# A change to a kernel

A Trainium2 kernel in Tile for eight cores. Each change is traced through the code before it is run; then its result is given, and at the end why.

## The inputs

From the reference program:

~~~python
D_MODEL = 1024
BATCH = 1
SEQ = 1024
DEPTH = 2
HEAD_DIM = 64
EPS = 1e-6
SWA_Q_HEADS = 8
SWA_KV_HEADS = 2
SWA_GROUP = SWA_Q_HEADS // SWA_KV_HEADS
WINDOW = 128
BLOCK = 128
SWA_WIDTH = SWA_Q_HEADS * HEAD_DIM
KV_WIDTH = SWA_KV_HEADS * HEAD_DIM
SSM_WIDTH = D_MODEL // 2
SSM_GROUP_CH = 16
SSM_GROUPS = SSM_WIDTH // SSM_GROUP_CH
SSM_STATE = 64
DT_MIN = 0.001
DT_MAX = 0.1
EVEN_IN = SWA_WIDTH + 2 * KV_WIDTH + SSM_WIDTH
EVEN_MIX = SWA_WIDTH + SSM_WIDTH
SB_HEADS = D_MODEL // HEAD_DIM
SB_WIDTH = SB_HEADS * HEAD_DIM
SB_BLOCK = 128
D_FF = -(-8 * D_MODEL // (3 * 256)) * 256
N_EVEN = (DEPTH + 1) // 2
N_ODD = DEPTH // 2
kernel_name = "hybrid_swa_s5_stickbreaking_trunk"
~~~

The reference program's inputs, by name, type and shape, before any split over the cores:

~~~text
x: bfloat16 [1, 1024, 1024]
even_norm: bfloat16 [1, 1024]
even_w_in: bfloat16 [1, 1024, 1280]
q_norm: bfloat16 [1, 64]
k_norm: bfloat16 [1, 64]
sinks: bfloat16 [1, 8]
ssm_a_re: bfloat16 [1, 32, 64]
ssm_a_im: bfloat16 [1, 32, 64]
ssm_b_re: bfloat16 [1, 32, 64, 16]
ssm_b_im: bfloat16 [1, 32, 64, 16]
ssm_c_re: bfloat16 [1, 32, 16, 64]
ssm_c_im: bfloat16 [1, 32, 16, 64]
ssm_d: bfloat16 [1, 512]
ssm_log_dt: bfloat16 [1, 32]
ssm_w_glu: bfloat16 [1, 512, 512]
ssm_b_glu: bfloat16 [1, 512]
even_w_out: bfloat16 [1, 1024, 1024]
odd_norm: bfloat16 [1, 1024]
odd_w_in: bfloat16 [1, 1024, 3072]
odd_w_out: bfloat16 [1, 1024, 1024]
ffn_norm: bfloat16 [2, 1024]
ffn_w_gate: bfloat16 [2, 1024, 2816]
ffn_w_up: bfloat16 [2, 1024, 2816]
ffn_w_down: bfloat16 [2, 2816, 1024]
~~~

## The kernel

This version passes the check below. Parts that the changes do not touch are left out, as marked.

~~~python
import concourse.bass as bass
import concourse.tile as tile
from concourse import mybir
from concourse.replica_groups import get_cc_xor_peer_info
F32, BF16, I32 = mybir.dt.float32, mybir.dt.bfloat16, mybir.dt.int32
AF = mybir.ActivationFunctionType
ALU = mybir.AluOpType
AX = mybir.AxisListType
ET = mybir.EngineType
GROUPS = [list(range(8))]
P = 128
D = 1024
KB = 8
DFF = 2816
EPS = 1e-6
TWO_PI = 6.283185
RND = 12582912.0
DBG = None
def input_shard_spec():
    c8 = ("core_a", "core_b", "hbm")
    return {
        "x": (None, c8, None),
# ... lines 23 to 32 left out
def kernel(tc, ins, outs):
    nc = tc.nc
    out = outs[0]
    V, S, G, T = nc.vector, nc.scalar, nc.gpsimd, nc.tensor
    def dbg(name, ap):
        if DBG is not None:
            DBG(nc, name, ap)
    with (
        tc.sbuf_pool(name="const", bufs=1) as const,
        tc.sbuf_pool(name="wgu", bufs=4) as wgu,
        tc.sbuf_pool(name="wdn", bufs=3) as wdn,
        tc.sbuf_pool(name="keep", bufs=1) as keep,
    ):
        psum = tc.psum_pool(name="ps", bufs=8)
        ps = psum.__enter__()
        pid = nc.sync.partition_id()
        def bank(name):
            return ps.tile([P, 512], F32, name=name, tag="b")
        def bank16(name):
            return ps.tile([P, 1024], BF16, name=name, tag="b")
        history = []
        def load(dst, src, after=()):
            d = nc.sync.dma_start(out=dst, in_=src)
            for x in (*history[-3:-2], *after):
                if x is not None:
                    tc.add_manual_dep(d.ins, x.ins.name, mybir.DependencyInfo(mybir.DependencyClass.Sync, mybir.DependencyReason.DATA))
            history.append(d)
        def ffn_tiles(l):
            wgv = ins["ffn_w_gate"][l].rearrange("(k p) n -> p k n", p=P)
            wuv = ins["ffn_w_up"][l].rearrange("(k p) n -> p k n", p=P)
            wdv = ins["ffn_w_down"][l].rearrange("(k p) n -> p k n", p=P)
            gu, dn, todo = [], [], []
            for j in range(6):
                w = 512 if j < 5 else 256
                t = wgu.tile([P, 2, KB, 512], BF16, name=f"gu{l}_{j}", tag="gu")
                for i, src in enumerate((wgv, wuv)):
                    for kh in range(2):
                        todo.append((t[:, i, 4 * kh : 4 * kh + 4, 0:w], src[:, 4 * kh : 4 * kh + 4, 512 * j : 512 * j + w]))
                gu.append(t)
                pool = wdn if l == 0 or j < 3 else wdx
                t = pool.tile([P, 4, D], BF16, name=f"dn{l}_{j}", tag="dn")
                for kh in range(0, w // P, 2):
                    todo.append((t[:, kh : kh + 2, :], wdv[:, 4 * j + kh : 4 * j + kh + 2, :]))
                dn.append(t)
            return gu, dn, todo
        ph1 = tc.sbuf_pool(name="ph1", bufs=1)
        p1 = ph1.__enter__()
        wg = p1.tile([P, 4, 512], BF16, name="wg")
        wo = p1.tile([P, 8, D], BF16, name="wo")
        gu0, dn0, todo0 = ffn_tiles(0)
        mix0 = tc.sbuf_pool(name="mix0", bufs=1)
        m0 = mix0.__enter__()
        f32t = lambda nm, shp, tag=None: m0.tile(shp, F32, name=nm, tag=tag or nm)
        b16t = lambda nm, shp, tag=None: m0.tile(shp, BF16, name=nm, tag=tag or nm)
# ... lines 87 to 92 left out
        yr = keep.tile([P, 512], BF16, name="yr")
        orr = keep.tile([P, 512], BF16, name="orr")
        ro = keep.tile([P, 8, P], BF16, name="ro")
        xo = keep.tile([P, D], BF16, name="xo")
        prj = tc.sbuf_pool(name="prj", bufs=1)
        mp = prj.__enter__()
        win = mp.tile([P, KB, 1280], BF16, name="win")
        xh = mp.tile([P, KB, P], BF16, name="xh")
        xl = mp.tile([P, KB, P], BF16, name="xl")
        order = tc.manual_schedule(engines={ET.PE, ET.Activation, ET.DVE, ET.Pool, ET.SP})
        order.__enter__()
        bc = lambda ap, shape: ap.to_broadcast(shape)
        rows_a = b16t("rows_a", [P, P])
# ... lines 106 to 114 left out
        rows_n = const.tile([24, P], BF16, name="rows_n")
# ... lines 116 to 120 left out
        wv = ins["even_w_in"][0].rearrange("(k p) n -> p k n", p=P)
        dma = nc.sync.dma_start
        first = [
            lambda: dma(out=rows_a[32:34, :], in_=ins["ssm_a_re"][0].rearrange("(j g) n -> j (g n)", g=2)),
# ... lines 125 to 132 left out
        S.dma_start(out=rows_g[:], in_=ins["even_norm"][0].rearrange("(k p) -> k p", p=P))
        S.dma_start(out=dt_in[:], in_=ins["ssm_log_dt"][0].rearrange("(j g) -> j g", g=2))
        for k in range(KB):
            dma(out=win[:, k, :], in_=wv[:, k, :])
            if k < len(first):
                first[k]()
        dma(out=gq[:], in_=ins["q_norm"][:, :].to_broadcast([P, 64]))
# ... lines 140 to 144 left out
        for _ in range(3):
            load(*todo0.pop(0))
        ident = const.tile([P, P], BF16, name="ident")
        G.memset(ident[:], 1.0)
        G.affine_select(out=ident[:], in_=ident[:], pattern=[[-1, P]], compare_op=ALU.is_equal, fill=0.0, base=0, channel_multiplier=1)
        m05 = const.tile([P, 10], F32, name="m05")
        V.memset(m05[:], -0.5)
        halfpi = const.tile([P, 1], F32, name="halfpi")
        V.memset(halfpi[:], TWO_PI / 4)
        cnt_i = m0.tile([P, 145], I32, name="cnt_i")
# ... lines 155 to 158 left out
        G.tensor_copy(out=cnt[:], in_=cnt_i[:])
        mask = b16t("mask", [P, 2, 256])
        NEG = -1e30
        G.memset(mask[:], 0.0)
        G.memset(mask[:, 1, 0:P], NEG)
        G.affine_select(out=mask[:, 0, 0:P], in_=mask[:, 0, 0:P], pattern=[[1, P]], compare_op=ALU.is_gt, fill=NEG, base=0, channel_multiplier=-1)
# ... lines 165 to 171 left out
        V.memset(h[:], 0.0)
        def rsqrt(v, y, t, ss, scale, filler=()):
            filler = list(filler)
            def fill():
                if filler:
                    filler.pop(0)()
            V.tensor_scalar(out=v, in0=ss, scalar1=scale, scalar2=EPS, op0=ALU.mult, op1=ALU.add)
            fill()
            V.tensor_scalar(out=y.bitcast(I32), in0=v.bitcast(I32), scalar1=-0.5, scalar2=1597463007.0, op0=ALU.mult, op1=ALU.add)
            fill()
            for _ in range(2):
                V.tensor_tensor(out=t, in0=y, in1=y, op=ALU.mult)
                fill()
                V.scalar_tensor_tensor(out=t, in0=t, scalar=-0.5, in1=v, op0=ALU.mult, op1=ALU.mult)
                fill()
                V.scalar_tensor_tensor(out=y, in0=t, scalar=1.5, in1=y, op0=ALU.add, op1=ALU.mult)
                fill()
            for f in filler:
                f()
        def rpow(out, ss, n, count):
            G.tensor_scalar(out=out, in0=ss, scalar1=count * EPS, scalar2=None, op0=ALU.add)
            G.tensor_tensor(out=out, in0=out, in1=m05[:, 0:n], op=ALU.pow)
# ... lines 194 to 197 left out
        G.tensor_scalar(out=rx[:], in0=rx[:], scalar1=32.0, scalar2=None, op0=ALU.mult)
# ... lines 199 to 203 left out
        V.tensor_copy(out=rows_a[0:2, :].rearrange("j (g n) -> j g n", g=2), in_=bc(dt_in[:].unsqueeze(2), [2, 2, 64]))
        V.tensor_copy(out=gev[:], in_=gp_[:, 0:8])
        def x_split(hf, ks_):
            for k in ks_:
                V.scalar_tensor_tensor(out=xl[:, k, :], in0=tpx[:, k * P : k * P + P], scalar=gev[:, k : k + 1], in1=xh[:, k, :], op0=ALU.mult, op1=ALU.subtract)
        def x_high(hf):
            V.tensor_tensor(out=xh[:, 4 * hf : 4 * hf + 4, :], in0=tpx[:, 512 * hf : 512 * hf + 512].rearrange("p (k t) -> p k t", k=4), in1=bc(gev[:, 4 * hf : 4 * hf + 4].unsqueeze(2), [P, 4, P]), op=ALU.mult)
        pu_, pk_, pq_ = bank("pu_"), bank("pk_"), bank("pq_")
        def project(k):
            st, sp = k == 0, k == KB - 1
            T.matmul(pk_[:, 0:256], lhsT=xh[:, k, :], rhs=win[:, k, 512:768], start=st, stop=False)
            T.matmul(pu_[:], lhsT=xh[:, k, :], rhs=win[:, k, 768:1280], start=st, stop=sp)
            T.matmul(pq_[:], lhsT=xh[:, k, :], rhs=win[:, k, 0:512], start=st, stop=False)
            T.matmul(pk_[:, 0:P], lhsT=xl[:, k, :], rhs=win[:, k, 512:640], start=False, stop=sp)
            T.matmul(pq_[:], lhsT=xl[:, k, :], rhs=win[:, k, 0:512], start=False, stop=sp)
# ... lines 219 to 221 left out
        V.tensor_copy(out=rows_a[96:100, :].rearrange("g (s p) -> g s p", s=8), in_=bc(d_in[:].unsqueeze(1), [4, 8, 16]))
# ... lines 223 to 229 left out
        V.tensor_copy(out=smv[:], in_=smp[:, 0:P])
# ... lines 231 to 235 left out
        G.tensor_tensor(out=fr[:], in0=ai, in1=dt_[:], op=ALU.mult)
        G.tensor_scalar(out=fr[:], in0=fr[:], scalar1=0.15915494309189535, scalar2=None, op0=ALU.mult)
        G.tensor_tensor(out=ex[:], in0=ar, in1=dt_[:], op=ALU.mult)
        NT_ = 145
# ... lines 240 to 250 left out
        G.tensor_tensor(out=gqk[:], in0=gq[:], in1=gk[:], op=ALU.mult)
        G.tensor_scalar(out=gqk[:], in0=gqk[:], scalar1=0.125, scalar2=None, op0=ALU.mult)
        V.tensor_scalar(out=r1[:], in0=tt[:], scalar1=RND, scalar2=-RND, op0=ALU.add, op1=ALU.add)
        V.tensor_tensor(out=tt[:], in0=tt[:], in1=r1[:], op=ALU.subtract)
        V.tensor_scalar(out=r1[:], in0=tt[:], scalar1=0.25, scalar2=RND, op0=ALU.add, op1=ALU.add)
        V.scalar_tensor_tensor(out=r1[:], in0=r1[:], scalar=-RND, in1=tt[:], op0=ALU.add, op1=ALU.subtract)
# ... lines 257 to 259 left out
        warm = f32t("warm", [P, 1])
        S.activation(warm[:], m05[:, 0:1], AF.Exp)
        den, t2, lm1, wr, wi = [f32t(n, [P, 2]) for n in ("den", "t2", "lm1", "wr", "wi")]
        V.tensor_tensor(out=den[:], in0=ar, in1=ar, op=ALU.mult)
        V.tensor_tensor(out=t2[:], in0=ai, in1=ai, op=ALU.mult)
        V.tensor_tensor(out=den[:], in0=den[:], in1=t2[:], op=ALU.add)
        V.reciprocal(out=den[:], in_=den[:])
# ... lines 267 to 275 left out
        V.tensor_copy(out=c_re[:], in_=cpv[:, :, 0:16])
        V.tensor_copy(out=c_im[:], in_=cpv[:, :, 32:48])
        lr, li = f32t("lr", [P, 2, 17]), f32t("li", [P, 2, 17])
        V.tensor_tensor(out=li[:], in0=mg[:], in1=sn[:, :, 0:17], op=ALU.mult)
        V.tensor_tensor(out=lr[:], in0=mg[:], in1=cs[:, :, 0:17], op=ALU.mult)
# ... lines 281 to 284 left out
        G.tensor_scalar(out=cni[:], in0=c_im[:], scalar1=-1.0, scalar2=None, op0=ALU.mult)
# ... lines 286 to 288 left out
        V.tensor_tensor(out=wb[:], in0=l1i, in1=ai, op=ALU.mult)
        V.tensor_tensor(out=wi[:], in0=l1i, in1=ar, op=ALU.mult)
        V.tensor_scalar(out=lm1[:], in0=l1r, scalar1=-1.0, scalar2=None, op0=ALU.add)
        V.tensor_tensor(out=wr[:], in0=lm1[:], in1=ar, op=ALU.mult)
        V.tensor_tensor(out=wa[:], in0=lm1[:], in1=ai, op=ALU.mult)
        V.tensor_tensor(out=wr[:], in0=wr[:], in1=wb[:], op=ALU.add)
        V.tensor_tensor(out=wi[:], in0=wi[:], in1=wa[:], op=ALU.subtract)
        V.tensor_tensor(out=wr[:], in0=wr[:], in1=den[:], op=ALU.mult)
        V.tensor_tensor(out=wi[:], in0=wi[:], in1=den[:], op=ALU.mult)
        def cmul(nm, xr, xi, yr, yi, shp, eng, outr, outi, conj=None):
            a, b, c, d = [m0.tile(shp, F32, name=nm + e, tag=f"cm{e}_{shp[1]}_{eng is G}")[:] for e in "abcd"]
            step = lambda o, p, q, op: (lambda: eng.tensor_tensor(out=o, in0=p, in1=q, op=op))
            return [
                step(a, xr, yr, ALU.mult), step(b, xi, yi, ALU.mult), step(c, xr, yi if conj is None else conj, ALU.mult),
                step(outr, a, b, ALU.subtract), step(d, xi, yr, ALU.mult), step(outi, c, d, ALU.add if conj is None else ALU.subtract),
            ]
# ... lines 305 to 334 left out
        ks = b16t("ks", [P, 2, 2, 2, 64])
# ... lines 336 to 342 left out
        S.copy(out=qs[:, :, 0, :], in_=pqv)
        for f in wrev[0]:
            f()
        V.tensor_reduce(out=sks[:], in_=sqk[:], axis=AX.X, op=ALU.add)
        rsqrt(fv[:], fk[:], ft[:], sks[:], 1.0 / 64, filler=wrev[1])
        V.tensor_scalar(out=fk[:], in0=fk[:], scalar1=rx[:], scalar2=None, op0=ALU.mult)
# ... lines 349 to 352 left out
        V.tensor_tensor(out=qs[:, :, 1, :], in0=pqv, in1=qs[:, :, 0, :], op=ALU.subtract)
        for d2 in range(2):
            V.tensor_tensor(out=ks[:, :, 1, d2, :], in0=kn[:], in1=ks[:, :, 0, 0, :], op=ALU.subtract)
        V.tensor_reduce(out=sqs[:], in_=sq[:], axis=AX.X, op=ALU.add)
        cc0 = tc.collective(replica_groups=GROUPS, shared_outs=[ur[:], vb[:], qkr[:], nfq[:]], sems=2)
        cc = cc0.__enter__()
        sem_u, sem_q = cc.sems
        inc = cc.remote_dma_broadcast_einops(ur[:], usd[:], remote_sem=sem_u, rearrange="R (c s) S f -> S (R c) s f", sizes={"c": 16, "s": 8})
        inc += cc.remote_dma_broadcast_einops(vb[:], vsd[:].rearrange("p a b d -> p (a b) d"), remote_sem=sem_u, rearrange="R p S f -> S p R f")
        cc.wait_inc(sem_u, inc, acquire=[ur[:], vb[:]])
        trig_u = cc.last_trigger
        for _ in range(3):
# ... lines 365 to 375 left out
        S.copy(out=v2[:].rearrange("p a b -> p (a b)"), in_=v2p[:, 0:512])
        S.copy(out=uc[:], in_=ur[:].rearrange("p s (g q) -> p g s q", g=4))
# ... lines 378 to 382 left out
        G.tensor_scalar(out=fqd[:, :, 0], in0=fqd[:, :, 0], scalar1=rx[:], scalar2=-8.0, op0=ALU.mult, op1=ALU.mult)
        V.tensor_copy(out=qksd[:, :, 0:P], in_=qtp[:].rearrange("p (s t) -> p s t", s=8))
        S.copy(out=kts[:].rearrange("p a b -> p (a b)"), in_=ktp[:, 0:512])
        V.tensor_copy(out=qksd[:, :, P:].rearrange("p (a b) f -> p a b f", a=2), in_=bc(kts[:].unsqueeze(2), [P, 2, 4, 256]))
        inc = cc.remote_dma_broadcast_einops(qkr[:], qksd[:], remote_sem=sem_q, rearrange="R p S f -> S p R f")
        inc += cc.remote_dma_broadcast_einops(nfq[:], fqd[:], remote_sem=sem_q, rearrange="R p S f -> S p R f")
        cc.wait_inc(sem_q, inc, acquire=[qkr[:], nfq[:]])
        trig_q = cc.last_trigger
        cc0.__exit__(None, None, None)
# ... lines 392 to 398 left out
        f32a = lambda nm, shp, tag=None: ma.tile(shp, F32, name=nm, tag=tag or nm)
        b16a = lambda nm, shp, tag=None: ma.tile(shp, BF16, name=nm, tag=tag or nm)
# ... lines 401 to 406 left out
        S.copy(out=u[:].rearrange("p a b -> p (a b)"), in_=up[:, 0:512])
        xp = bank("xp")
        for ri in range(2):
            for g in range(4):
                j, r0 = g // 2, 64 * (g % 2)
                o = (2 * ri + j) * P
                T.matmul(xp[r0 : r0 + 64, o : o + P], lhsT=v2[:, 2 * j + ri, r0 : r0 + 64], rhs=u[:, g, :], start=True, stop=True)
        m1p = [bank("m1p0"), bank("m1p1")]
        for j in range(2):
            for t in range(8):
                for w, c, st in ((wrev_r, c_re, True), (wrev_i, cni, False)):
                    for g2 in range(2):
                        r0 = 64 * g2
                        T.matmul(m1p[g2][:, j * P + 16 * t : j * P + 16 * t + 16], lhsT=w[r0 : r0 + 64, j, 7 - t : 15 - t, :].rearrange("p b q -> p (b q)"), rhs=c[r0 : r0 + 64, j, :], start=st, stop=not st)
        m1 = b16a("m1", [P, 4, P])
        for g2 in range(2):
            S.copy(out=m1[:].rearrange("p (j g) t -> p g j t", g=2)[:, g2], in_=m1p[g2][:, 0:256].rearrange("p (j t) -> p j t", j=2))
        ct, st = cs[:, :, 17:145], sn[:, :, 17:145]
        xpv = xp[:].rearrange("p (r j c) -> p r j c", r=2, j=2)
        z = f32a("z", [P, 2, 2, P])
        za, zb, zc, zd = [f32a(n, [P, 2, P]) for n in ("za", "zb", "zc", "zd")]
        V.tensor_tensor(out=za[:], in0=xpv[:, 0], in1=ct, op=ALU.mult)
        V.tensor_tensor(out=zb[:], in0=xpv[:, 1], in1=st, op=ALU.mult)
        V.tensor_tensor(out=zc[:], in0=xpv[:, 1], in1=ct, op=ALU.mult)
        V.tensor_tensor(out=zd[:], in0=xpv[:, 0], in1=st, op=ALU.mult)
        V.tensor_tensor(out=z[:, 0], in0=za[:], in1=zb[:], op=ALU.add)
        V.tensor_tensor(out=z[:, 1], in0=zc[:], in1=zd[:], op=ALU.subtract)
        gs = f32a("gs", [P, 2, 2, P])
        V.tensor_tensor_scan(out=gs[:].rearrange("p a b c -> p (a b c)"), data0=m8[:].rearrange("p a c -> p (a c)"), data1=z[:].rearrange("p a b c -> p (a b c)"), initial=0.0, op0=ALU.mult, op1=ALU.add)
        nsnk = f32a("nsnk", [P, 1])
        fq = f32a("fq", [P, 8])
        G.tensor_scalar(out=nsnk[:], in0=snk[:], scalar1=-1.0, scalar2=None, op0=ALU.mult)
        G.tensor_scalar(out=fq[:], in0=nfq[:, :, 0], scalar1=-1.0, scalar2=None, op0=ALU.mult)
# ... lines 440 to 442 left out
        def scores(i):
            scs[i] = bank(f"sc{i}")
            for n in (2 * i, 2 * i + 1):
                o = scs[i][:, 256 * (n % 2) : 256 * (n % 2) + 256]
                T.matmul(o, lhsT=ident[:], rhs=mask[:, 1 if n == 0 else 0, :], start=True, stop=False)
                k0 = max(n - 1, 0)
                for e in range(2):
                    T.matmul(o[:, 256 - (n + 1 - k0) * P :], lhsT=qkr[:, n, 0:P], rhs=qkr[:, k0 : n + 1, P + e * P : 2 * P + e * P], start=False, stop=(e == 1))
        def rowmax(i):
            m = mx[:, 2 * i : 2 * i + 2]
            V.reduce_max(out=m, in_=scs[i][:].rearrange("p (n k) -> p n k", n=2), axis=AX.X)
            V.tensor_tensor(out=m, in0=m, in1=nfq[:, 2 * i : 2 * i + 2, 0], op=ALU.mult)
            V.tensor_scalar(out=m, in0=m, scalar1=nsnk[:], scalar2=None, op0=ALU.min)
        def exps(i):
            for n in (2 * i, 2 * i + 1):
                S.activation(pr[:, n, :], scs[i][:, 256 * (n % 2) : 256 * (n % 2) + 256], AF.Exp, scale=fq[:, n : n + 1], bias=mx[:, n : n + 1], accum_out=rs[:, n : n + 1])
        def denom(hf):
            h4 = slice(4 * hf, 4 * hf + 4)
            V.tensor_tensor(out=rs[:, h4], in0=rs[:, h4], in1=es[:, h4], op=ALU.add)
            V.tensor_scalar(out=rs[:, h4], in0=rs[:, h4], scalar1=0.25, scalar2=None, op0=ALU.mult)
            V.reciprocal(out=rs[:, h4], in_=rs[:, h4])
        ptps, ptts, opp = {}, {}, {}
        def pflip(i):
            ptps[i] = bank16(f"ptp{i}")
            ptts[i] = b16a(f"pt{i}", [P, 4, P])
            for n2 in range(2):
                for b in range(2):
                    T.transpose(ptps[i][:, (2 * n2 + b) * P : (2 * n2 + b + 1) * P], pr[:, 2 * i + n2, b * P : b * P + P], ident[:])
        def pcopy(i, eng):
            eng(out=ptts[i][:].rearrange("p a b -> p (a b)"), in_=ptps[i][:, 0:512])
        def pv(i):
            if i % 2 == 0:
                opp[i // 2] = bank(f"op{i // 2}")
            for n in (2 * i, 2 * i + 1):
                o = opp[i // 2][:, (n % 4) * 64 : (n % 4) * 64 + 64]
                if n > 0:
                    T.matmul(o, lhsT=ptts[i][:, 2 * (n % 2), :], rhs=vb[:, n - 1, :], start=True, stop=False)
                T.matmul(o, lhsT=ptts[i][:, 2 * (n % 2) + 1, :], rhs=vb[:, n, :], start=(n == 0), stop=True)
        def oout(hf):
            h4 = slice(4 * hf, 4 * hf + 4)
            V.tensor_tensor(out=osb[:, h4, :], in0=opp[hf][:, 0:256].rearrange("p (n d) -> p n d", n=4), in1=bc(rs[:, h4].unsqueeze(2), [P, 4, 64]), op=ALU.mult)
        scores(0)
        V.tensor_tensor(out=za[:], in0=gs[:, 0], in1=ct, op=ALU.mult)
        G.tensor_tensor(out=zc[:], in0=gs[:, 1], in1=ct, op=ALU.mult)
        V.tensor_tensor(out=zb[:], in0=gs[:, 1], in1=st, op=ALU.mult)
        V.tensor_tensor(out=zd[:], in0=gs[:, 0], in1=st, op=ALU.mult)
        V.tensor_tensor(out=h[:, 0, :, 1 : P + 1], in0=za[:], in1=zb[:], op=ALU.subtract)
        V.tensor_tensor(out=h[:, 1, :, 1 : P + 1], in0=zc[:], in1=zd[:], op=ALU.add)
        rowmax(0)
        scores(1)
        yp = [bank("yp0"), bank("yp1")]
        for j in range(2):
            for g2 in range(2):
                T.matmul(yp[g2][:, j * P : j * P + P], lhsT=u[:, 2 * j + g2, :], rhs=m1[:, 2 * j + g2, :], start=True, stop=False)
                T.matmul(yp[g2][:, j * P : j * P + P], lhsT=u[:, 2 * j + g2, :], rhs=dmat[:, 2 * j + g2, :], start=False, stop=False)
            for ri, m in enumerate((m3r, m3i)):
                for g2 in range(2):
                    r0 = 64 * g2
# ... lines 501 to 506 left out
        for g2 in range(2):
            S.activation(y2[:, g2, :], yp[g2][:, 0:256], AF.Square)
        V.tensor_scalar(out=y2[:], in0=y2[:], scalar1=0.044715, scalar2=1.0, op0=ALU.mult, op1=ALU.add)
        for g2 in range(2):
            V.tensor_tensor(out=y2[:, g2, :], in0=y2[:, g2, :], in1=yp[g2][:, 0:256], op=ALU.mult)
# ... lines 512 to 517 left out
        for g2 in range(2):
            for j in range(2):
                V.scalar_tensor_tensor(out=ysb[:, :, 32 * j + 16 * g2 : 32 * j + 16 * g2 + 16], in0=yt[:, g2, P * j : P * j + P].rearrange("p (t q) -> p t q", t=8), scalar=1.0, in1=yp[g2][:, P * j : P * j + P].rearrange("p (t q) -> p t q", t=8), op0=ALU.add, op1=ALU.mult)
        cc1 = tc.collective(replica_groups=GROUPS, shared_outs=[yr[:], orr[:]], sems=2)
        cc = cc1.__enter__()
        inc = cc.remote_dma_broadcast_einops(yr[:].rearrange("p (r f) -> p r f", r=8), ysb[:], remote_sem=cc.sems[0], rearrange="R (S c) s f -> S (c s) R f", sizes={"c": 16, "s": 8})
        cc.wait_inc(cc.sems[0], inc, acquire=[yr[:]])
        trig_y = cc.last_trigger
        rowmax(3)
        exps(3)
# ... lines 528 to 536 left out
        pflip(3)
        pcopy(3, S.copy)
        oout(0)
        pv(2)
        pv(3)
        denom(1)
        oout(1)
        inc = cc.remote_dma_broadcast_einops(orr[:].rearrange("p (r f) -> p r f", r=8), osb[:], remote_sem=cc.sems[1], rearrange="R p S f -> S p R f")
        cc.wait_inc(cc.sems[1], inc, acquire=[orr[:]])
        trig = cc.last_trigger
        cc1.__exit__(None, None, None)
        dbg("ysb", ysb[:])
        dbg("osb", osb[:])
        def all_to_all(dst, src):
            with tc.collective(replica_groups=GROUPS, shared_outs=[dst], sems=1) as cc:
                inc = cc.remote_dma_broadcast_einops(dst, src, remote_sem=cc.sems[0], rearrange="R p S f -> S p R f")
                cc.wait_inc(cc.sems[0], inc, acquire=[dst])
                return cc.last_trigger
        for _ in range(2):
            load(*todo0.pop(0), after=[trig_y])
        for t in todo0:
            load(*t, after=[trig])
        def flip4(nm, src):
            tp = bank16(nm + "p")
            dst = p1.tile([P, 4, P], BF16, name=nm)
            for k in range(4):
                T.transpose(tp[:, k * P : k * P + P], src[:, k * P : k * P + P], ident[:])
            S.copy(out=dst[:, 0:2].rearrange("p a b -> p (a b)"), in_=tp[:, 0:256])
            V.tensor_copy(out=dst[:, 2:4].rearrange("p a b -> p (a b)"), in_=tp[:, 256:512])
            return dst
        gp = bank("gp")
        T.matmul(gp[:], lhsT=ones1[:], rhs=bglu[:], start=True, stop=False)
        yT = flip4("yT", yr)
        for k in range(4):
            T.matmul(gp[:], lhsT=yT[:, k, :], rhs=wg[:, k, :], start=False, stop=(k == 3))
        th = p1.tile([P, 512], BF16, name="th")
        yg = p1.tile([P, 512], BF16, name="yg")
        for hf in range(2):
            c = slice(256 * hf, 256 * hf + 256)
            S.activation(th[:, c], gp[:, c], AF.Tanh, scale=0.25)
            V.scalar_tensor_tensor(out=yg[:, c], in0=th[:, c], scalar=1.0, in1=yr[:, c], op0=ALU.add, op1=ALU.mult)
        ygT = flip4("ygT", yg)
        xpy = [bank(f"xpy{hf}") for hf in range(2)]
        xpo = [bank(f"xpo{hf}") for hf in range(2)]
        for k in range(4):
            for hf in range(2):
                T.matmul(xpy[hf][:], lhsT=ygT[:, k, :], rhs=wo[:, 4 + k, hf * 512 : hf * 512 + 512], start=(k == 0), stop=(k == 3))
        x1 = keep.tile([P, D], F32, name="x1", tag="xa")
        x1b = keep.tile([P, D], BF16, name="x1b", tag="xb")
        oT = flip4("oT", orr)
        for hf in range(2):
            V.scalar_tensor_tensor(out=x1[:, hf * 512 : hf * 512 + 512], in0=xpy[hf][:], scalar=0.25, in1=xo[:, hf * 512 : hf * 512 + 512], op0=ALU.mult, op1=ALU.add)
        for hf in range(2):
            for k in range(4):
                T.matmul(xpo[hf][:], lhsT=oT[:, k, :], rhs=wo[:, k, hf * 512 : hf * 512 + 512], start=(k == 0), stop=(k == 3))
        for hf in range(2):
            V.scalar_tensor_tensor(out=x1b[:, hf * 512 : hf * 512 + 512], in0=xpo[hf][:], scalar=0.25, in1=x1[:, hf * 512 : hf * 512 + 512], op0=ALU.mult, op1=ALU.add)
        rnp = bank16("rnp")
        T.transpose(rnp[:, 0:24], rows_n[:], ident[0:24, 0:24])
        gn = const.tile([P, 24], F32, name="gn")
        S.copy(out=gn[:], in_=rnp[:, 0:24])
        g_ffn, g_odd = [gn[:, 0:8], gn[:, 8:16]], gn[:, 16:24]
        order.__exit__(None, None, None)
        att.__exit__(None, None, None)
        mix0.__exit__(None, None, None)
        ph1.__exit__(None, None, None)
        wdx_ = tc.sbuf_pool(name="wdx", bufs=3)
        wdx = wdx_.__enter__()
        ph2 = tc.sbuf_pool(name="ph2", bufs=1)
        p2 = ph2.__enter__()
        wo1 = p2.tile([P, 8, D], BF16, name="wo1")
        wq = p2.tile([P, KB, 384], BF16, name="wq")
        wqv = ins["odd_w_in"][0].rearrange("(k p) n -> p k n", p=P)
        wo1v = ins["odd_w_out"][0].rearrange("(r p) n -> p r n", p=P)
        for i in range(3):
            load(wq[:, :, i * P : i * P + P], wqv[:, :, bass.ds(i * D + pid * P, P)])
        def norm_t(pool, nm, xr, gain):
            jk = pool.tile([P, D], BF16, name=nm + "jk")
            s1 = pool.tile([P, 2], F32, name=nm + "s1")
            for hf in range(2):
                S.activation(jk[:, hf * 512 : hf * 512 + 512], xr[:, hf * 512 : hf * 512 + 512], AF.Square, accum_out=s1[:, hf : hf + 1])
            s2 = pool.tile([P, 1], F32, name=nm + "s2")
            G.tensor_tensor(out=s2[:], in0=s1[:, 0:1], in1=s1[:, 1:2], op=ALU.add)
            r = pool.tile([P, 1], F32, name=nm + "r")
            rpow(r[:], s2[:], 1, D)
            hn = pool.tile([P, D], BF16, name=nm + "hn")
            ht = [pool.tile([P, 2, P], BF16, name=nm + f"ht{i}") for i in range(4)]
            for i in range(4):
                V.tensor_scalar(out=hn[:, i * 256 : i * 256 + 256], in0=xr[:, i * 256 : i * 256 + 256], scalar1=r[:], scalar2=32.0, op0=ALU.mult, op1=ALU.mult)
                tp = bank16(nm + f"tp{i}")
                for k in range(2):
                    T.transpose(tp[:, k * P : k * P + P], hn[:, (2 * i + k) * P : (2 * i + k + 1) * P], ident[:])
                V.tensor_tensor(out=ht[i][:], in0=tp[:, 0:256].rearrange("p (k t) -> p k t", k=2), in1=bc(gain[:, 2 * i : 2 * i + 2].unsqueeze(2), [P, 2, P]), op=ALU.mult)
            return ht
        def ffn(l, xr, xb, gu, dn, cols, finish):
            with tc.sbuf_pool(name=f"ffn{l}", bufs=2) as fp:
                ht = []
                for i in range(2):
                    tp = bank16(f"xt{l}_{i}")
                    t = fp.tile([P, 4, P], BF16, name=f"ht{l}_{i}")
                    for k in range(4):
                        T.transpose(tp[:, k * P : k * P + P], xb[:, (4 * i + k) * P : (4 * i + k + 1) * P], ident[:])
                    for k in range(2):
                        S.activation(t[:, k, :], tp[:, k * P : k * P + P], AF.Copy, scale=g_ffn[l][:, 4 * i + k : 4 * i + k + 1])
                    V.tensor_tensor(out=t[:, 2:4, :], in0=tp[:, 256:512].rearrange("p (k t) -> p k t", k=2), in1=g_ffn[l][:, 4 * i + 2 : 4 * i + 4].unsqueeze(2).to_broadcast([P, 2, P]), op=ALU.mult)
                    ht.append(t)
                jk = fp.tile([P, D], BF16, name=f"jk{l}")
                rr = fp.tile([P, 1], F32, name=f"rr{l}")
                S.activation(jk[:], xr[:], AF.Square, accum_out=rr[:])
                rpow(rr[:], rr[:], 1, D)
                G.tensor_scalar(out=rr[:], in0=rr[:], scalar1=32.0, scalar2=None, op0=ALU.mult)
                acc = [bank(f"acc{l}_{i}") for i in range(len(cols))]
                hh, hT = {}, {}
                def up(j, between):
                    w = 512 if j < 5 else 256
                    pg, pu = bank(f"pg{l}_{j}"), bank(f"pu{l}_{j}")
                    for i, pp in enumerate((pg, pu)):
                        for k in range(KB):
                            T.matmul(pp[:, 0:w], lhsT=ht[k // 4][:, k % 4, :], rhs=gu[j][:, i, k, 0:w], start=(k == 0), stop=(k == KB - 1))
                        if i == 0 and between is not None:
                            flip(between)
                    sg = fp.tile([P, 512], F32, name=f"sg{l}_{j}", tag="sg")
                    S.activation(sg[:, 0:w], pg[:, 0:w], AF.Silu, scale=rr[:])
                    hh[j] = fp.tile([P, 512], BF16, name=f"hh{l}_{j}", tag="hh")
                    V.scalar_tensor_tensor(out=hh[j][:, 0:w], in0=pu[:, 0:w], scalar=rr[:], in1=sg[:, 0:w], op0=ALU.mult, op1=ALU.mult)
                def flip(j):
                    w = 512 if j < 5 else 256
                    tp = bank16(f"ft{l}_{j}")
                    for k in range(w // P):
                        T.transpose(tp[:, k * P : k * P + P], hh[j][:, k * P : k * P + P], ident[:])
                    hT[j] = fp.tile([P, 4, P], BF16, name=f"hT{l}_{j}", tag="hT" if len(cols) == 2 else f"hT{j}", bufs=2 if len(cols) == 2 else 1)
                    V.tensor_copy(out=hT[j][:, 0 : w // P, :].rearrange("p a b -> p (a b)"), in_=tp[:, 0:w])
                def down(j, which):
                    w = 512 if j < 5 else 256
                    for k in range(w // P):
                        for i in which:
                            a, e = cols[i]
                            T.matmul(acc[i][:, 0 : e - a], lhsT=hT[j][:, k, :], rhs=dn[j][:, k, a:e], start=(j == 0 and k == 0), stop=(j == 5 and k == w // P - 1))
                with tc.manual_schedule(engines={ET.PE}):
                    early = (0, 1) if len(cols) == 2 else (0,)
                    for j in range(6):
                        up(j, j - 1 if j else None)
                        if j > 0:
                            down(j - 1, early)
                    if len(cols) == 3:
                        down(0, (1,))
                        down(1, (1,))
                    flip(5)
                    if len(cols) == 3:
                        down(2, (1,))
                    down(5, early)
                    for i in early:
                        finish(i, acc[i])
                    if len(cols) == 3:
                        for j in range(3, 6):
                            down(j, (1,))
                        finish(1, acc[1])
                        for j in range(6):
                            down(j, (2,))
                        finish(2, acc[2])
        x2 = keep.tile([P, D], F32, name="x2")
        def fin0(hf, acc):
            V.tensor_tensor(out=x2[:, hf * 512 : hf * 512 + 512], in0=acc[:], in1=x1[:, hf * 512 : hf * 512 + 512], op=ALU.add)
        def x1_full():
            for hf in range(2):
                V.scalar_tensor_tensor(out=x1[:, hf * 512 : hf * 512 + 512], in0=xpo[hf][:], scalar=0.25, in1=x1[:, hf * 512 : hf * 512 + 512], op0=ALU.mult, op1=ALU.add)
        x1_full()
        dbg("x1", x1[:])
        ffn(0, x1, x1b, gu0, dn0, [(0, 512), (512, 1024)], fin0)
        dbg("x2", x2[:])
        mix1 = tc.sbuf_pool(name="mix1", bufs=1)
        m1_ = mix1.__enter__()
        causal = m1_.tile([P, P], BF16, name="causal")
        G.memset(causal[:], 0.0)
        G.affine_select(out=causal[:], in_=causal[:], pattern=[[-1, P]], compare_op=ALU.is_gt, fill=NEG, base=0, channel_multiplier=1)
        zeros = m1_.tile([P, 1024], BF16, name="zeros")
        G.memset(zeros[:], 0.0)
        mixh = tc.sbuf_pool(name="mixh", bufs=1)
        mh = mixh.__enter__()
        ht = norm_t(mh, "no", x2, g_odd)
        H = [mh.tile([P, 8, 2, P], BF16, name=f"H{i}") for i in range(4)]
        with tc.collective(replica_groups=GROUPS, shared_outs=[h[:] for h in H], sems=4) as cc:
            for i in range(4):
                inc = cc.remote_dma_broadcast_einops(H[i][:], ht[i][:], remote_sem=cc.sems[i], repeat="R p k t -> S p R k t")
                cc.wait_inc(cc.sems[i], inc, acquire=[H[i][:]])
            trig = cc.last_trigger
        gu1, dn1, todo1 = ffn_tiles(1)
        for i in range(4):
            load(wo1[:, 2 * i : 2 * i + 2, :], wo1v[:, 2 * i : 2 * i + 2, :], after=[trig])
        for t in todo1:
            load(*t)
        qT = m1_.tile([P, 1024], BF16, name="qT")
        kT = m1_.tile([P, 1024], BF16, name="kT")
        vv = m1_.tile([P, 8, P], BF16, name="vv")
        pp = [[bank(f"pq{i}{hf}") for hf in range(2)] for i in range(3)]
        for k in range(KB):
            hk = H[k // 2][:, :, k % 2, :]
            for i in range(2):
                for hf in range(2):
                    T.matmul(pp[i][hf][:], lhsT=wq[:, k, i * P : i * P + P], rhs=hk[:, 4 * hf : 4 * hf + 4, :], start=(k == 0), stop=(k == KB - 1))
            for r in range(8):
                T.matmul(pp[2][r // 4][:, (r % 4) * P : (r % 4) * P + P], lhsT=hk[:, r, :], rhs=wq[:, k, 2 * P : 3 * P], start=(k == 0 and r % 4 == 0), stop=(k == KB - 1 and r % 4 == 3))
        for hf in range(2):
            S.copy(out=qT[:, 512 * hf : 512 * hf + 512], in_=pp[0][hf][:])
            V.tensor_copy(out=kT[:, 512 * hf : 512 * hf + 512], in_=pp[1][hf][:])
        for hf in range(2):
            V.tensor_copy(out=vv[:, 4 * hf : 4 * hf + 4, :].rearrange("p a b -> p (a b)"), in_=pp[2][hf][:])
        mixh.__exit__(None, None, None)
        psum.__exit__(None, None, None)
        mixs = tc.sbuf_pool(name="mixs", bufs=3)
        ms = mixs.__enter__()
        psz = tc.psum_pool(name="psz", bufs=2)
        pz = psz.__enter__()
        so = m1_.tile([P, 8, P], BF16, name="so")
        cum = [ms.tile([P, 1025], F32, name=f"cum{i}", tag=f"cum{i}", bufs=1) for i in range(3)]
        for c in cum:
            G.memset(c[:, 1024:1025], 1.0)
        items = [(qb, h_) for qb in (1, 3, 5, 7, 6, 4, 2, 0) for h_ in range(2)]
        sg, wt, wT, po = {}, {}, {}, {}
        def logits(i):
            qb, h_ = items[i]
            r0, n = 64 * h_, (qb + 1) * P
            zp = pz.tile([P, 1024], F32, name=f"zp{i}", tag="zp")
            for a in range(0, n, 512):
                e = min(a + 512, n)
                T.matmul(zp[:, a:e], lhsT=qT[r0 : r0 + 64, qb * P : n], rhs=kT[r0 : r0 + 64, a:e], start=True, stop=(e < n))
            T.matmul(zp[:, n - P : n], lhsT=ident[:], rhs=causal[:], start=False, stop=True)
            sg[i] = ms.tile([P, 1024], F32, name=f"sg{i}", tag="sg")
            S.activation(sg[i][:, 0:n], zp[:, 0:n], AF.Sigmoid, scale=-0.125)
        def scan(i):
            n = (items[i][0] + 1) * P
            c = cum[i % 3]
            V.tensor_tensor_scan(out=c[:, 1024 - n : 1024][:, ::-1], data0=sg[i][:, 0:n][:, ::-1], data1=zeros[:, 0:n], initial=1.0, op0=ALU.mult, op1=ALU.add)
            wt[i] = ms.tile([P, 1024], BF16, name=f"wt{i}", tag="wt")
            G.tensor_tensor(out=wt[i][:, 0:n], in0=c[:, 1025 - n : 1025], in1=c[:, 1024 - n : 1024], op=ALU.subtract)
        def turn(i):
            n = (items[i][0] + 1) * P
            tp = pz.tile([P, 1024], BF16, name=f"tp{i}", tag="tp")
            for a in range(0, n, P):
                T.transpose(tp[:, a : a + P], wt[i][:, a : a + P], ident[:])
            wT[i] = ms.tile([P, 1024], BF16, name=f"wT{i}", tag="wT")
            S.copy(out=wT[i][:, 0:n], in_=tp[:, 0:n])
        def values(i):
            qb, h_ = items[i]
            r0 = 64 * h_
            if h_ == 0:
                po[qb] = pz.tile([P, P], F32, name=f"po{qb}", tag="po")
            for kb in range(qb + 1):
                T.matmul(po[qb][r0 : r0 + 64, :], lhsT=vv[:, kb, r0 : r0 + 64], rhs=wT[i][:, kb * P : kb * P + P], start=(kb == 0), stop=(kb == qb))
            if h_ == 1:
                S.copy(out=so[:, qb, :], in_=po[qb][:])
        NI = len(items)
        with tc.manual_schedule(engines={ET.PE, ET.Activation, ET.DVE, ET.Pool}):
            logits(0)
            for s_ in range(NI + 4):
# ... lines 792 to 794 left out
                    scan(s_)
                if 0 <= s_ - 2 < NI:
                    turn(s_ - 2)
                if 0 <= s_ - 3 < NI:
                    values(s_ - 3)
        dbg("so", so[:])
        psz.__exit__(None, None, None)
        psum = tc.psum_pool(name="ps2", bufs=8)
        ps = psum.__enter__()
        all_to_all(ro[:], so[:])
        mixs.__exit__(None, None, None)
        mix1.__exit__(None, None, None)
        x3b = keep.tile([P, D], BF16, name="x3b", tag="xb")
        x3 = keep.tile([P, D], F32, name="x3", tag="xa")
        for hf in range(2):
            xp3 = bank(f"xp3_{hf}")
            for r in range(8):
                T.matmul(xp3[:], lhsT=ro[:, r, :], rhs=wo1[:, r, hf * 512 : hf * 512 + 512], start=(r == 0), stop=(r == 7))
            V.tensor_tensor(out=x3b[:, hf * 512 : hf * 512 + 512], in0=xp3[:], in1=x2[:, hf * 512 : hf * 512 + 512], op=ALU.add)
            V.tensor_tensor(out=x3[:, hf * 512 : hf * 512 + 512], in0=xp3[:], in1=x2[:, hf * 512 : hf * 512 + 512], op=ALU.add)
        dbg("x3", x3[:])
        ph2.__exit__(None, None, None)
        cols1 = [(0, 512), (512, 768), (768, 1024)]
        with tc.sbuf_pool(name="fin", bufs=1) as fin:
            ya = [fin.tile([P, 8, e - a], BF16, name=f"ya{i}") for i, (a, e) in enumerate(cols1)]
            for t in ya:
                G.memset(t[:], 0.0)
            cc = tc.collective(replica_groups=GROUPS, shared_outs=[t[:] for t in ya], sems=3)
            tcc = cc.__enter__()
            def fin1(i, acc):
                a, e = cols1[i]
                V.tensor_tensor(out=ya[i][:, 0, :], in0=acc[:, 0 : e - a], in1=x3[:, a:e], op=ALU.add)
                for arm in tc.SwitchCoreId([ET.Pool], n=128):
                    r = arm.logical % 8
                    if r:
                        to = get_cc_xor_peer_info(arm.logical, r)
                        tcc.remote_dma(ya[i][:, r, :], ya[i][:, 0, :], remote_sem=tcc.sems[i], pid=to.peer_pid, routing_id=to.peer_routing_id, dma_engine_mask=to.peer_dma_mask)
                    else:
                        if i == 0:
                            tcc.wait_entry_barrier(synchronizes=[t[:] for t in ya])
                        inc = 0
                        for q in range(1, 8):
                            inc += get_cc_xor_peer_info(arm.logical + q, q).peer_dma_mask.bit_count()
                        tcc.wait_inc(tcc.sems[i], inc, acquire=[ya[i][:]])
                nc.sync.dma_start(out=out[0].rearrange("(r p) d -> p r d", p=P)[:, :, a:e], in_=ya[i][:])
            ffn(1, x3, x3b, gu1, dn1, cols1, fin1)
            cc.__exit__(None, None, None)
        wdx_.__exit__(None, None, None)
        psum.__exit__(None, None, None)
~~~

## The check

Each version is built for the chip and then run in the instruction-level simulator with its race detector on. The run must end, and the outputs must be finite and agree with the reference within bounds. A version can fail by a data race, a semaphore race, a deadlock, NaN or inf, wrong values, a read of memory that it has not written, or a refusal by the build. The simulator fills memory that was never written with NaN and refuses most reads of bytes that still belong to an earlier tile. Tile gives a tile its slot at its first write; tiles of one tag take their slots in the order in which the code first writes them, while other ready work may be reordered; a deadlock over slots is found when the kernel is built.

## Change 1, to the kernel above

~~~diff
--- before.py
+++ after.py
@@ -50,6 +50,10 @@
             return ps.tile([P, 512], F32, name=name, tag="b")
         def bank16(name):
             return ps.tile([P, 1024], BF16, name=name, tag="b")
+        def warm_up(n, src):
+            w = bank("warm")
+            for _ in range(n):
+                T.matmul(w[:], lhsT=ident[:], rhs=src, start=True, stop=True)
         history = []
         def load(dst, src, after=()):
             d = nc.sync.dma_start(out=dst, in_=src)
@@ -547,11 +551,6 @@
         cc1.__exit__(None, None, None)
         dbg("ysb", ysb[:])
         dbg("osb", osb[:])
-        def all_to_all(dst, src):
-            with tc.collective(replica_groups=GROUPS, shared_outs=[dst], sems=1) as cc:
-                inc = cc.remote_dma_broadcast_einops(dst, src, remote_sem=cc.sems[0], rearrange="R p S f -> S p R f")
-                cc.wait_inc(cc.sems[0], inc, acquire=[dst])
-                return cc.last_trigger
         for _ in range(2):
             load(*todo0.pop(0), after=[trig_y])
         for t in todo0:
@@ -612,17 +611,17 @@
             load(wq[:, :, i * P : i * P + P], wqv[:, :, bass.ds(i * D + pid * P, P)])
         def norm_t(pool, nm, xr, gain):
             jk = pool.tile([P, D], BF16, name=nm + "jk")
-            s1 = pool.tile([P, 2], F32, name=nm + "s1")
-            for hf in range(2):
-                S.activation(jk[:, hf * 512 : hf * 512 + 512], xr[:, hf * 512 : hf * 512 + 512], AF.Square, accum_out=s1[:, hf : hf + 1])
-            s2 = pool.tile([P, 1], F32, name=nm + "s2")
-            G.tensor_tensor(out=s2[:], in0=s1[:, 0:1], in1=s1[:, 1:2], op=ALU.add)
-            r = pool.tile([P, 1], F32, name=nm + "r")
-            rpow(r[:], s2[:], 1, D)
+            s1 = pool.tile([P, 4], F32, name=nm + "s1")
+            for i, (a, e) in enumerate(((0, 512), (512, 768), (768, 1024))):
+                S.activation(jk[:, a:e], xr[:, a:e], AF.Square, accum_out=s1[:, i : i + 1])
+            V.tensor_tensor(out=s1[:, 3:4], in0=s1[:, 0:1], in1=s1[:, 1:2], op=ALU.add)
+            V.tensor_tensor(out=s1[:, 3:4], in0=s1[:, 3:4], in1=s1[:, 2:3], op=ALU.add)
+            v, r, t_ = [pool.tile([P, 1], F32, name=nm + n) for n in ("v", "r", "t")]
+            rsqrt(v[:], r[:], t_[:], s1[:, 3:4], 1.0 / D)
             hn = pool.tile([P, D], BF16, name=nm + "hn")
             ht = [pool.tile([P, 2, P], BF16, name=nm + f"ht{i}") for i in range(4)]
             for i in range(4):
-                V.tensor_scalar(out=hn[:, i * 256 : i * 256 + 256], in0=xr[:, i * 256 : i * 256 + 256], scalar1=r[:], scalar2=32.0, op0=ALU.mult, op1=ALU.mult)
+                V.tensor_scalar(out=hn[:, i * 256 : i * 256 + 256], in0=xr[:, i * 256 : i * 256 + 256], scalar1=r[:], scalar2=None, op0=ALU.mult)
                 tp = bank16(nm + f"tp{i}")
                 for k in range(2):
                     T.transpose(tp[:, k * P : k * P + P], hn[:, (2 * i + k) * P : (2 * i + k + 1) * P], ident[:])
@@ -666,9 +665,9 @@
                         T.transpose(tp[:, k * P : k * P + P], hh[j][:, k * P : k * P + P], ident[:])
                     hT[j] = fp.tile([P, 4, P], BF16, name=f"hT{l}_{j}", tag="hT" if len(cols) == 2 else f"hT{j}", bufs=2 if len(cols) == 2 else 1)
                     V.tensor_copy(out=hT[j][:, 0 : w // P, :].rearrange("p a b -> p (a b)"), in_=tp[:, 0:w])
-                def down(j, which):
+                def down(j, which, ks=None):
                     w = 512 if j < 5 else 256
-                    for k in range(w // P):
+                    for k in ks or range(w // P):
                         for i in which:
                             a, e = cols[i]
                             T.matmul(acc[i][:, 0 : e - a], lhsT=hT[j][:, k, :], rhs=dn[j][:, k, a:e], start=(j == 0 and k == 0), stop=(j == 5 and k == w // P - 1))
@@ -676,19 +675,16 @@
                     early = (0, 1) if len(cols) == 2 else (0,)
                     for j in range(6):
                         up(j, j - 1 if j else None)
-                        if j > 0:
+                        if 0 < j < 5:
                             down(j - 1, early)
-                    if len(cols) == 3:
-                        down(0, (1,))
-                        down(1, (1,))
+                    down(4, early, range(0, 3))
                     flip(5)
-                    if len(cols) == 3:
-                        down(2, (1,))
-                    down(5, early)
+                    down(4, early, range(3, 4))
                     for i in early:
+                        down(5, (i,))
                         finish(i, acc[i])
                     if len(cols) == 3:
-                        for j in range(3, 6):
+                        for j in range(6):
                             down(j, (1,))
                         finish(1, acc[1])
                         for j in range(6):
@@ -696,7 +692,9 @@
                         finish(2, acc[2])
         x2 = keep.tile([P, D], F32, name="x2")
         def fin0(hf, acc):
-            V.tensor_tensor(out=x2[:, hf * 512 : hf * 512 + 512], in0=acc[:], in1=x1[:, hf * 512 : hf * 512 + 512], op=ALU.add)
+            for a in (0, 256) if hf else (0,):
+                e = 512 if a or not hf else 256
+                V.tensor_tensor(out=x2[:, hf * 512 + a : hf * 512 + e], in0=acc[:, a:e], in1=x1[:, hf * 512 + a : hf * 512 + e], op=ALU.add)
         def x1_full():
             for hf in range(2):
                 V.scalar_tensor_tensor(out=x1[:, hf * 512 : hf * 512 + 512], in0=xpo[hf][:], scalar=0.25, in1=x1[:, hf * 512 : hf * 512 + 512], op0=ALU.mult, op1=ALU.add)
@@ -713,13 +711,17 @@
         G.memset(zeros[:], 0.0)
         mixh = tc.sbuf_pool(name="mixh", bufs=1)
         mh = mixh.__enter__()
+        warm1 = m1_.tile([P, 1], F32, name="warm1")
         ht = norm_t(mh, "no", x2, g_odd)
         H = [mh.tile([P, 8, 2, P], BF16, name=f"H{i}") for i in range(4)]
-        with tc.collective(replica_groups=GROUPS, shared_outs=[h[:] for h in H], sems=4) as cc:
-            for i in range(4):
-                inc = cc.remote_dma_broadcast_einops(H[i][:], ht[i][:], remote_sem=cc.sems[i], repeat="R p k t -> S p R k t")
-                cc.wait_inc(cc.sems[i], inc, acquire=[H[i][:]])
-            trig = cc.last_trigger
+        cc2 = tc.collective(replica_groups=GROUPS, shared_outs=[*(h[:] for h in H), ro[:]], sems=5)
+        cc = cc2.__enter__()
+        for i in range(4):
+            inc = cc.remote_dma_broadcast_einops(H[i][:], ht[i][:], remote_sem=cc.sems[i], repeat="R p k t -> S p R k t")
+            cc.wait_inc(cc.sems[i], inc, acquire=[H[i][:]])
+        trig = cc.last_trigger
+        S.activation(warm1[:], m05[:, 0:1], AF.Sigmoid)
+        warm_up(10, wq[:, 0:2, 0:256])
         gu1, dn1, todo1 = ffn_tiles(1)
         for i in range(4):
             load(wo1[:, 2 * i : 2 * i + 2, :], wo1v[:, 2 * i : 2 * i + 2, :], after=[trig])
@@ -739,8 +741,8 @@
         for hf in range(2):
             S.copy(out=qT[:, 512 * hf : 512 * hf + 512], in_=pp[0][hf][:])
             V.tensor_copy(out=kT[:, 512 * hf : 512 * hf + 512], in_=pp[1][hf][:])
-        for hf in range(2):
-            V.tensor_copy(out=vv[:, 4 * hf : 4 * hf + 4, :].rearrange("p a b -> p (a b)"), in_=pp[2][hf][:])
+        S.copy(out=vv[:, 0:4, :].rearrange("p a b -> p (a b)"), in_=pp[2][0][:])
+        V.tensor_copy(out=vv[:, 4:8, :].rearrange("p a b -> p (a b)"), in_=pp[2][1][:])
         mixh.__exit__(None, None, None)
         psum.__exit__(None, None, None)
         mixs = tc.sbuf_pool(name="mixs", bufs=3)
@@ -748,7 +750,7 @@
         psz = tc.psum_pool(name="psz", bufs=2)
         pz = psz.__enter__()
         so = m1_.tile([P, 8, P], BF16, name="so")
-        cum = [ms.tile([P, 1025], F32, name=f"cum{i}", tag=f"cum{i}", bufs=1) for i in range(3)]
+        cum = [ms.tile([P, 1025], F32, name=f"cum{i}", tag=f"cum{i}", bufs=1) for i in range(4)]
         for c in cum:
             G.memset(c[:, 1024:1025], 1.0)
         items = [(qb, h_) for qb in (1, 3, 5, 7, 6, 4, 2, 0) for h_ in range(2)]
@@ -765,10 +767,11 @@
             S.activation(sg[i][:, 0:n], zp[:, 0:n], AF.Sigmoid, scale=-0.125)
         def scan(i):
             n = (items[i][0] + 1) * P
-            c = cum[i % 3]
+            c = cum[i % 4]
             V.tensor_tensor_scan(out=c[:, 1024 - n : 1024][:, ::-1], data0=sg[i][:, 0:n][:, ::-1], data1=zeros[:, 0:n], initial=1.0, op0=ALU.mult, op1=ALU.add)
-            wt[i] = ms.tile([P, 1024], BF16, name=f"wt{i}", tag="wt")
-            G.tensor_tensor(out=wt[i][:, 0:n], in0=c[:, 1025 - n : 1025], in1=c[:, 1024 - n : 1024], op=ALU.subtract)
+            wt[i] = ms.tile([P, 1024], BF16, name=f"wt{i}", tag="wt", bufs=4)
+            E = V if i >= 14 or i in (7, 11) else G
+            E.tensor_tensor(out=wt[i][:, 0:n], in0=c[:, 1025 - n : 1025], in1=c[:, 1024 - n : 1024], op=ALU.subtract)
         def turn(i):
             n = (items[i][0] + 1) * P
             tp = pz.tile([P, 1024], BF16, name=f"tp{i}", tag="tp")
@@ -801,24 +804,30 @@
         psz.__exit__(None, None, None)
         psum = tc.psum_pool(name="ps2", bufs=8)
         ps = psum.__enter__()
-        all_to_all(ro[:], so[:])
+        inc = cc.remote_dma_broadcast_einops(ro[:], so[:], remote_sem=cc.sems[4], rearrange="R p S f -> S p R f")
+        cc.wait_inc(cc.sems[4], inc, acquire=[ro[:]])
+        cc2.__exit__(None, None, None)
+        S.activation(warm1[:], m05[:, 0:1], AF.Silu)
+        order = tc.manual_schedule(engines={ET.PE, ET.DVE})
+        order.__enter__()
+        warm_up(12, wo1[:, 0, 0:512])
         mixs.__exit__(None, None, None)
         mix1.__exit__(None, None, None)
         x3b = keep.tile([P, D], BF16, name="x3b", tag="xb")
         x3 = keep.tile([P, D], F32, name="x3", tag="xa")
+        xp3 = [bank(f"xp3_{hf}") for hf in range(2)]
         for hf in range(2):
-            xp3 = bank(f"xp3_{hf}")
             for r in range(8):
-                T.matmul(xp3[:], lhsT=ro[:, r, :], rhs=wo1[:, r, hf * 512 : hf * 512 + 512], start=(r == 0), stop=(r == 7))
-            V.tensor_tensor(out=x3b[:, hf * 512 : hf * 512 + 512], in0=xp3[:], in1=x2[:, hf * 512 : hf * 512 + 512], op=ALU.add)
-            V.tensor_tensor(out=x3[:, hf * 512 : hf * 512 + 512], in0=xp3[:], in1=x2[:, hf * 512 : hf * 512 + 512], op=ALU.add)
+                T.matmul(xp3[hf][:], lhsT=ro[:, r, :], rhs=wo1[:, r, hf * 512 : hf * 512 + 512], start=(r == 0), stop=(r == 7))
+        for dst in (x3b, x3):
+            for hf in range(2):
+                V.tensor_tensor(out=dst[:, hf * 512 : hf * 512 + 512], in0=xp3[hf][:], in1=x2[:, hf * 512 : hf * 512 + 512], op=ALU.add)
+        order.__exit__(None, None, None)
         dbg("x3", x3[:])
         ph2.__exit__(None, None, None)
-        cols1 = [(0, 512), (512, 768), (768, 1024)]
+        cols1 = [(0, 512), (512, 896), (896, 1024)]
         with tc.sbuf_pool(name="fin", bufs=1) as fin:
             ya = [fin.tile([P, 8, e - a], BF16, name=f"ya{i}") for i, (a, e) in enumerate(cols1)]
-            for t in ya:
-                G.memset(t[:], 0.0)
             cc = tc.collective(replica_groups=GROUPS, shared_outs=[t[:] for t in ya], sems=3)
             tcc = cc.__enter__()
             def fin1(i, acc):
~~~

### Trace

1. The diff, in order.
 - `warm_up(n, src)`: one PSUM bank of tag "b", `n` matmuls with `ident`, never read.
 - `all_to_all` removed.
 - `norm_t`: `s1` [P,4], three Square accumulations, two Vector adds, `rsqrt`; `scalar2=32.0` dropped.
 - `down` gains `ks`; the ffn loop order changes (tags "hT", "acc").
 - `fin0`: half 1 in two pieces.
 - `cc2`: collective over H[0..3] and `ro`, 5 semaphores, left open; `warm1` [P,1]; `warm_up(10, ...)`.
 - `vv[:, 0:4]` copied by Scalar.
 - `cum` 3→4, `wt` bufs 3→4, some subtracts on Vector.
 - `ro` broadcast on `cc.sems[4]`, `cc2` closed, Silu warm, manual order for PE/DVE, `warm_up(12, ...)`, `xp3` as two banks.
 - `cols1` becomes 512/384/128; `G.memset(t[:], 0.0)` over `ya` removed.

2. `warm_up`. Is every operand written? `ident` is filled by Pool early. `wq[:, 0:2, 0:256]` is 2×256 = 512 columns, from the loads of blocks i=0 and 1 (columns 0:128 and 128:256). `wo1[:, 0, 0:512]` lies in the load with i=0. The output is [P,512] F32 = 2048 B, one bank, which the Trainium skill gives as the limit of one matmul. Each has start and stop true and only TensorE touches the bank. At the second call `ps` is already the "ps2" pool. Closed by `ps = psum.__enter__()` standing above it.

3. `norm_t`. Does the scale survive? Before: (ss + 1024·EPS)^-0.5 · 32. Now: `rsqrt(v[:], r[:], t_[:], s1[:, 3:4], 1.0 / D)` gives (ss/1024 + EPS)^-0.5, which is the same number. Columns 0, 1, 2 are written by `accum_out` over 0:512, 512:768 and 768:1024, covering the row once; column 3 is written by the first add before the second reads it. The Newton step writes `t_` before reading it. Values agree.

4. `down` order. Loop j=0..5: `up(j, j-1)` flips j-1, and `if 0 < j < 5` issues down(0) at j=1, down(1) at j=2, down(3) at j=4. After the loop come down(4) with k=0,1,2, flip(5), down(4) with k=3, then down(5) for each i. Each (j,k) occurs once; start falls at j=0,k=0 and stop at j=5,k=1. For two columns "hT" has 2 slots: hT[4] reuses hT[2]'s slot, finished at j=3, and hT[5] reuses hT[3]'s, finished at j=4. For three columns each hT has its own tag, so columns 1 and 2 may run all six j later. `dn1` has three slots in `wdn` and three in `wdx`, six tiles, so delaying columns 1 and 2 starves no load of that layer. No cycle appears.

5. `fin0`. hf=0: a=0, e=512. hf=1: a=0 gives e=256, a=256 gives e=512. So x2 is written at 0:512, 512:768 and 768:1024, all of it.

6. `cc2`. Can one wait be met by another's increments? H[0..3] use sems 0..3, and `ro` uses sem 4 with its own `wait_inc`, so each count is separate. `ro` sits in `keep`, and no other printed line writes it. `mixh.__exit__` now comes before `cc2.__exit__`, so the space of `ht` and `H` can go to `mixs` while the collective is open. H is acquired by waits and read by matmuls, so its arrivals precede its release. Whether a send's reading of `ht` is held until completion rests on the builder, which tracks DMA accessors of a tile; the printed lines do not show a fault, so this stays a residual doubt.

7. Attention. `c = cum[i % 4]` matches four tiles, each with column 1024 set by `for c in cum`. `E = V if i >= 14 or i in (7, 11) else G` reads SBUF only, legal on both engines. For i=0 the bytes are 1025-256..1024, for i=7 (qb=7) all 1025, for i=15 the last 129; each is covered by the scan plus the 1.0 column.

8. Space with `mixs` open, bytes per partition: wgu 65536, wdn 24576, wdx 24576, printed keep tiles 16384, ph2 16384+6144, mix1 256+5·2048+32 = 10528, mixs sg 12288, wt 8192, wT 6144, cum 4·4128 = 16512. Sum: 207264. Against the skill's about 208 KiB (about 212,800) about 5,500 remain for `const`, of which about 700 is printed (ident 256, rows_n 256, gn 96, m05 64, halfpi 32). Other constants may be in left-out lines, so the total is not finished here; printed ones fit.

9. `x3`. Both `xp3` banks stop before DVE reads them. x3b reuses x1b's slot ("xb") and x3 reuses x1's ("xa"); their readers are in layer 0's ffn, long before. The PE order warm, xp3[0], xp3[1] waits on `ro` and `wo1`. This holds together.

10. `ya` without the memset. Who writes each row on each core? `V.tensor_tensor(out=ya[i][:, 0, :], ...)` writes row 0 everywhere. The switch picks one arm per core by `arm.logical`. With r=1..7 the arm does `tcc.remote_dma(ya[i][:, r, :], ya[i][:, 0, :], ...)` towards the peer at xor r. For r=1 that is 1 xor 1 = 0; for r=5, 5 xor 5 = 0; for r=7, 0. All seven sends go to core 0, in rows 1..7. Core 0's own arm waits on seven sends with `acquire=[ya[i][:]]`.

11. Is core 0 whole? Row 0 is its own and rows 1..7 come from peers before the wait ends. Yes.

12. Are cores 1..7 whole? No core sends to them. Yet `nc.sync.dma_start(out=..., in_=ya[i][:])` stands after the `for arm` loop, outside any arm, so every core runs it over all eight rows. On core 3 and i=0 it reads row 0 (written) and rows 1..7, 7·512·2 = 7168 B per partition. The only writer of those rows on that core was `G.memset(t[:], 0.0)`, now gone. The wait with `acquire` lies in the r=0 arm, which core 3 does not execute.

13. What do these bytes hold? `fin` opens just after `ph2.__exit__`, above `wdx`; if pools stack, it takes the space where ph2 stood. `ya` needs 8192+6144+2048 = 16384 B, exactly the size of `wo1`, ph2's first tile. The bytes would be stale weights of an earlier tile, which the simulator refuses to read; fresh memory would be NaN instead. Could `shared_outs` count as a write? It names the targets; no printed line puts data there on cores 1..7.

14. Weighing. The store on cores 1..7 of rows nobody wrote occurs on every schedule, beginning with i=0. The doubts in steps 6 and 8 are only possible. The alternative outcome is a pass if the claim by the collective satisfies the checker and only core 0's output counts. The forecast is a refused read of `ya` in the output DMA.

Verdict before the run: it reads memory that it has not written, or goes out of bounds (chance of passing: 20 in 100).

### Result

The version read memory that it had not written, or went out of bounds.

~~~text
concourse.bass_interp.WorkerFailure: Worker process crashed during simulation: 4 (exit code 1)
Worker 4 raised RuntimeError: Attempt to read data for sbuf tensor ya0_1794 (id: 265) accessed memory that's potentially conflicting with
- wo1_872 (line 606, id: 153)
~~~

## Trying a fix

Steps 12 and 13 found this. Worker 4 reads `ya0` for the output DMA; its rows 1 to 7 have no writer there, and the bytes still belong to `wo1`. Restoring `G.memset(t[:], 0.0)` before the collective gives every core a writer, ordered before core 0's arrivals.

~~~diff
--- before.py
+++ after.py
@@ -829,4 +829,6 @@
         with tc.sbuf_pool(name="fin", bufs=1) as fin:
             ya = [fin.tile([P, 8, e - a], BF16, name=f"ya{i}") for i, (a, e) in enumerate(cols1)]
+            for t in ya:
+                G.memset(t[:], 0.0)
             cc = tc.collective(replica_groups=GROUPS, shared_outs=[t[:] for t in ya], sems=3)
             tcc = cc.__enter__()
~~~

The three memsets write all eight rows on every core, after the last reads of `wo1` and ahead of the entry barrier that synchronizes `ya`. They add no space and no semaphore count, and the same lines stood in the passing kernel. The remaining risk is a fault that the crash hid, in the long-open `cc2` or the 512/384/128 split. The run had already reached the last layer on worker 4, so this weighs little. Chance of passing: 88 in 100.

The patched version passed the check.

The run confirms that a writer for all rows of `ya` on every core is enough; the patched version was not run on a chip. The patch cures the fault: the bytes that the store reads are now defined on every core, zeros in rows 1 to 7 of the seven non-receiving ones. It gives up the change's removal of the memset and puts that Pool work back. The store, which reads all eight rows on every core, is another place to mend.

## Why change 1 failed

The rule, from the check and the message, is that the simulator refuses most reads of bytes that still belong to an earlier tile. In the passing kernel `G.memset(t[:], 0.0)` gave rows 1 to 7 a value. `wait_inc` cannot replace it: it only announces a count, and the join pads the other arms.

On a chip (not run) seven cores would store stale weights in `out`; whether anyone uses those copies the printed code does not show.

The trace in hindsight. The forecast was right, and by the true cause, found in steps 12 and 13.

Step 10, "Core 0's own arm waits on seven sends", is false: `wait_inc` executes nothing there; it is the later DMA reading `ya[i]` that waits before it reads. Step 11's "before the wait ends" and step 12's "The wait with `acquire`" lean on the same idea.

Step 1 lists "acc" as a tag. It is only part of the names: `bank` gives those tiles the tag "b".

Step 4's list leaves out `down(2, early)`, which the loop issues at j=3; its conclusion that each (j,k) occurs once holds only with that call.

Step 7, "1025-256..1024", is false for i=0: the second operand `c[:, 1024 - n : 1024]` starts at 768, so columns 768 to 1024, 257 of them; the scan and the 1.0 column still cover them.

Steps 6 and 8 rested on the builder and left-out lines; the patched version keeps those lines and passes, in the simulator only. Step 13's stacking was a guess that the message bears out.

To carry over. When a change removes a memset from a buffer that remote sends fill, list for each core which rows are still written, then check that every read of the buffer on that core stays within those rows, the reads after a per-core switch included.
